# A change to a kernel

A Trainium2 kernel in Tile. Each change is traced through the code before it is run; then its result is given, and at the end why.

## The inputs

From the reference program:

~~~python
D_MODEL = 1024
BATCH = 1
SEQ = 2048
DEPTH = 1
HEAD_DIM = 64
N_Q_HEADS = 8
N_KV_HEADS = 2
Q_PER_KV = N_Q_HEADS // N_KV_HEADS
ATTN_WIDTH = N_Q_HEADS * HEAD_DIM
KV_WIDTH = N_KV_HEADS * HEAD_DIM
WINDOW = 128
ATTN_BLOCK = 128
ROPE_THETA = 10000.0
SSM_HEADS = 8
SSM_HEAD_DIM = 64
SSM_WIDTH = SSM_HEADS * SSM_HEAD_DIM
SSM_GROUPS = 2
HEADS_PER_GROUP = SSM_HEADS // SSM_GROUPS
D_STATE = 128
CONV_WIDTH = 4
CHUNK = 128
CONV_CH = SSM_WIDTH + 2 * SSM_GROUPS * D_STATE
MIX_WIDTH = ATTN_WIDTH + SSM_WIDTH
IN_PROJ = ATTN_WIDTH + 2 * KV_WIDTH + SSM_WIDTH + CONV_CH + SSM_HEADS
D_FF = -(-8 * D_MODEL // (3 * 256)) * 256
N_MOD = 6
EPS = 1e-6
kernel_name = "hymba_swa_sink_ssd_adaln_layer"
~~~

The reference program's inputs, by name, type and shape:

~~~text
x: float32 [1, 2048, 1024]
c: float32 [1, 1024]
positions: int32 [1, 2048]
w_ada: float32 [1, 1024, 6144]
b_ada: float32 [1, 6144]
norm1_w: float32 [1, 1024]
w_in: float32 [1, 1024, 2312]
conv_w: float32 [1, 4, 1024]
conv_b: float32 [1, 1024]
dt_bias: float32 [1, 8]
a_log: float32 [1, 8]
d_skip: float32 [1, 8]
attn_sinks: float32 [1, 8]
ssm_norm_w: float32 [1, 512]
w_out: float32 [1, 1024, 1024]
norm2_w: float32 [1, 1024]
w_gate_up: float32 [1, 1024, 5632]
w_down: float32 [1, 2816, 1024]
final_norm_w: float32 [1024]
~~~

## The kernel

This version passes the check below. Parts that the changes do not touch are left out, as marked.

~~~python
import math
from contextlib import ExitStack
import numpy as np
import concourse.bass as bass
import concourse.tile as tile
from concourse import mybir
from concourse.masks import make_identity
from concourse._compat import with_exitstack
F32 = mybir.dt.float32
F32R = mybir.dt.float32r
I32 = mybir.dt.int32
AF = mybir.ActivationFunctionType
ALU = mybir.AluOpType
P = 128
S = 2048
D = 1024
KT = D // P
T = 512
NB = S // T
NT = T // P
FF = 2816
NF = FF // P
G = 4
EPS = 1e-6
NEG = -1e30
RAW, SPLIT = 5, 6
TMP, M1, M2, M4 = 9, 3, 8, 4
RATIO, RATIO_UP = 1.6, 0.55
HALF = 32
ROPE_THETA = 10000.0
# ... lines 31 to 33 left out
PI_IN = float(np.nextafter(np.float32(math.pi), np.float32(0)))
ROUND = 1.5 * 2.0 ** 23
@with_exitstack
def hymba_layer(ctx, tc, xT, crow, pos, wada, vecs, rows, wq, wkv, wz, wx, wo, wgu, wd4, wd2, outT):
    nc = tc.nc
    cst = ctx.enter_context(tc.tile_pool(name="cst", bufs=1))
    wt = ctx.enter_context(tc.tile_pool(name="wt", bufs=1))
    fw = ctx.enter_context(tc.tile_pool(name="fw", bufs=1))
    mixing, projecting = ExitStack(), ExitStack()
    sb = mixing.enter_context(tc.tile_pool(name="mix", bufs=1, side="right"))
    ip = projecting.enter_context(tc.tile_pool(name="inp", bufs=1))
    pp = ctx.enter_context(tc.tile_pool(name="pp", bufs=1, space=bass.MemoryType.PSUM))
    dr = ctx.enter_context(tc.tile_pool(name="dr", bufs=1, space=bass.MemoryType.DRAM))
    def big(tag, bufs, dt=F32, pool=sb):
        return pool.tile([P, T], dt, name=tag, tag=tag, bufs=bufs)
    def pair(tag, bufs, dt=F32R, pool=sb):
        two = pool.tile([P, 2, T], dt, name=tag, tag=tag, bufs=bufs)
        return two[:, 0, :], two[:, 1, :]
    def bank(tag, bufs):
        return pp.tile([P, T], F32, name=tag, tag=tag, bufs=bufs)
    def dense():
        return bank("d", 4)
    def side_bank(i):
        return bank(("am", "at", "sm", "st")[i], 1)
    def tmp():
        return big("t", TMP, pool=fw)
    def m2(dt=F32):
        return big("m2", M2, dt)
    def m4():
        return sb.tile([P, 2, T], F32R, name="m4", tag="m4", bufs=M4)
    def m1():
        return small([P, 2 * P], "m1", M1)
    def norm_bank():
        return dense()
    def small(shape, name, bufs=2, dt=F32, pool=sb):
        return pool.tile(shape, dt, name=name, tag=name, bufs=bufs)
    def const(shape, name, dt=F32, pool=sb):
        return pool.tile(shape, dt, name=name, tag=name, bufs=1)
    vec = const([P, 116], "vec", pool=cst)
    nc.sync.dma_start(vec, vecs)
    row = const([P, 32], "row")
    nc.sync.dma_start(row, rows.broadcast_to([P, 32]))
    posi = const([P, S // P], "posi", I32, pool=ip)
    nc.sync.dma_start(posi, pos)
    csil = small([P, D], "csil", 1, pool=ip)
    nc.sync.dma_start(csil, crow.broadcast_to([P, D]))
    b_ada, n1w, n2w, fw_ = vec[:, 0:48], vec[:, 48:56], vec[:, 56:64], vec[:, 64:72]
    conv_w = vec[:, 72:104].rearrange("p (c i) -> p c i", i=4)
    conv_b, snw = vec[:, 104:112], vec[:, 112:116]
    dt_bias, a_log, d_skip, sinks = (row[:, i * 8:(i + 1) * 8] for i in range(4))
    ident = const([P, P], "ident", pool=cst)
    make_identity(nc, ident)
    ones = const([P, P], "ones", pool=cst)
    nc.gpsimd.memset(ones, 1.0)
    upper = const([P, P], "upper")
    nc.gpsimd.affine_select(out=upper, in_=ones, pattern=[[1, P]], compare_op=ALU.is_ge, fill=0.0,
                            base=0, channel_multiplier=-1)
    later_f = big("it", 3, pool=ip)[:, 0:P]
    nc.gpsimd.affine_select(out=later_f, in_=ones, pattern=[[-1, P]], compare_op=ALU.is_ge, fill=0.0,
                            base=-1, channel_multiplier=1)
# ... lines 94 to 100 left out
    nc.gpsimd.affine_select(out=amask[:, P:2 * P], in_=amask[:, P:2 * P], pattern=[[-1, P]],
                            compare_op=ALU.is_ge, fill=NEG, base=0, channel_multiplier=1)
    halo = const([P, 8, 3], "halo", pool=ip)
    nc.gpsimd.memset(halo, 0.0)
    invf = const([P, HALF], "invf", pool=ip)
    freqs = np.float32(ROPE_THETA) ** (-np.arange(HALF, dtype=np.float32) / np.float32(HALF))
    for j in range(HALF):
        nc.gpsimd.memset(invf[:, j:j + 1], float(freqs[j]))
    for i in range(2):
        cs, th = csil[:, i * T:(i + 1) * T], big("it", 3, pool=ip)
        nc.scalar.activation(th, cs, AF.Tanh, scale=0.5)
        nc.vector.scalar_tensor_tensor(cs, th, 1.0, cs, ALU.add, ALU.mult)
    mod = const([P, 48], "mod", pool=cst)
    def ada(i, tag, bufs, pool=sb):
        w = pool.tile([P, 2, T], F32, name=tag, tag=tag, bufs=bufs).rearrange("p h t -> p (h t)")
        load = nc.sync.dma_start(w, wada[i])
        dot = nc.vector.tensor_tensor_reduce(w, w, csil, 0.5, b_ada[:, i:i + 1], ALU.mult, ALU.add, mod[:, i:i + 1])
        return load, dot
    dsh = const([P, 4], "dsh", pool=cst)
    scl1 = const([P, 8], "scl1", pool=ip)
    scl2 = const([P, 8], "scl2", pool=cst)
    sh1, gate1, sh2, gate2 = (mod[:, i * 8:(i + 1) * 8] for i in (0, 2, 3, 5))
    cos = const([P, S // P, HALF], "cos", pool=ip)
    sin = const([P, S // P, HALF], "sin", pool=ip)
    def rope_tables():
        posf = const([P, S // P], "posf", pool=ip)
        nc.vector.tensor_copy(posf, posi)
        ang = big("it", 3, pool=ip)
        ang3 = ang.rearrange("p (t j) -> p t j", j=HALF)
        nc.vector.tensor_tensor(ang3, posf.unsqueeze(2).broadcast_to([P, S // P, HALF]),
                                invf.unsqueeze(1).broadcast_to([P, S // P, HALF]), ALU.mult)
        for dst, turn in ((sin, 0.0), (cos, 0.25)):
            k, r = big("it", 3, pool=ip), big("it", 3, pool=ip)
            nc.vector.tensor_scalar(k, ang, 1.0 / (2 * math.pi), turn, ALU.mult, ALU.add)
            nc.vector.tensor_scalar(k, k, ROUND, None, ALU.add)
            nc.vector.tensor_scalar(k, k, ROUND, turn, ALU.subtract, ALU.subtract)
            nc.vector.scalar_tensor_tensor(r, k, -TWO_PI_1, ang, ALU.mult, ALU.add)
            nc.vector.scalar_tensor_tensor(r, k, -TWO_PI_2, r, ALU.mult, ALU.add)
            nc.vector.scalar_tensor_tensor(r, k, -TWO_PI_3, r, ALU.mult, ALU.add)
            nc.vector.tensor_scalar(r, r, PI_IN, -PI_IN, ALU.min, ALU.max)
            nc.scalar.activation(dst.rearrange("p t j -> p (t j)"), r, AF.Sin)
    def rsqrt(y, ms, n, eng=nc.vector):
        scr = small([P, 3, 8], "rsq", 1, pool=cst)
        a, b, xh = (scr[:, i, :n] for i in range(3))
        nc.vector.tensor_scalar(a.bitcast(I32), ms.bitcast(I32), 1, None, ALU.logical_shift_right)
        nc.vector.tensor_scalar(y.bitcast(I32), a.bitcast(I32), -1.0, float(0x5F3759DF), ALU.mult, ALU.add)
        if eng is nc.gpsimd:
            eng.tensor_scalar(xh, ms, -0.5, 0.0, ALU.mult, ALU.add)
            for _ in range(3):
                eng.tensor_tensor(a, y, y, ALU.mult)
                eng.tensor_tensor(b, a, xh, ALU.mult)
                eng.tensor_scalar(a, b, 1.0, 1.5, ALU.mult, ALU.add)
                eng.tensor_tensor(y, a, y, ALU.mult)
            return
        for _ in range(3):
            nc.vector.tensor_tensor(a, y, y, ALU.mult)
            nc.vector.scalar_tensor_tensor(b, a, -0.5, ms, ALU.mult, ALU.mult)
            nc.vector.scalar_tensor_tensor(y, b, 1.5, y, ALU.add, ALU.mult)
# ... lines 159 to 161 left out
        split.last = nc.vector.tensor_tensor(lo, x, hi.bitcast(F32), ALU.subtract)
        return hi, lo
    turn = [0]
    def weight(src, n=T, share=False):
        raw = wt.tile([P, 528], F32, name="raw", tag="raw", bufs=RAW)
        two = wt.tile([P, 2, 528], F32R, name="w", tag="w", bufs=SPLIT)
        hi, lo = two[:, 0, :n], two[:, 1, :n]
        nc.sync.dma_start(raw[:, :n], src)
        nc.scalar.activation(hi, raw[:, :n], AF.Copy)
        turn[0] += share
        eng = nc.vector if share and turn[0] % 3 == 0 else nc.gpsimd
        eng.tensor_tensor(lo, raw[:, :n], hi.bitcast(F32), ALU.subtract)
        return hi, lo
    def mm3(out, ahi, alo, bhi, blo, first, last):
        nc.tensor.matmul(out, ahi, bhi, start=first, stop=False)
        nc.tensor.matmul(out, ahi, blo, start=False, stop=False)
        nc.tensor.matmul(out, alo, bhi, start=False, stop=last)
    def square_into(acc, x, first, eng=nc.gpsimd, tmp=tmp):
        if first:
            nc.scalar.activation(acc, x, AF.Square)
        else:
            sq = tmp()[:, 0:x.shape[1]]
            nc.scalar.activation(sq, x, AF.Square)
            eng.tensor_tensor(acc, acc, sq, ALU.add)
    def rstd(acc, eng=nc.vector, st=None):
        st, n = norm_bank() if st is None else st, acc.shape[1] // P
        for t in range(n):
            nc.tensor.matmul(st[:, 2 * t:2 * t + 2], acc[:, t * P:(t + 1) * P], ones[:, 0:2], start=True, stop=True)
        ms = small([P, NT], "ms", 2, pool=cst)[:, 0:n]
        nc.vector.tensor_scalar(ms, st[:, 0:2 * n].rearrange("p (t k) -> p t k", k=2)[:, :, 0], 1.0 / D, EPS,
                                ALU.mult, ALU.add)
        y = small([P, NT], "rstd", 5, pool=cst)[:, 0:n]
        rsqrt(y, ms, n, eng)
        return y
    def spread(y, eng=nc.vector, bc=None):
        dg, n = tmp(), y.shape[1]
        for t in range(n):
            spread.last = eng.tensor_scalar(dg[:, t * P:(t + 1) * P], ident, y[:, t:t + 1], 0.0, ALU.mult, ALU.add)
        bc = (norm_bank() if bc is None else bc)[:, 0:n * P]
        nc.tensor.matmul(bc, ones, dg[:, 0:n * P], start=True, stop=True)
        return bc
    def modulated(x, bc, scale, shift):
        h = tmp()
        nc.vector.scalar_tensor_tensor(h, x, scale, bc, ALU.mult, ALU.mult)
        hi, lo = pair("hl", 8, pool=ip)
        nc.scalar.activation(hi, h, AF.Identity, bias=shift)
        nc.vector.scalar_tensor_tensor(lo, h, shift, hi.bitcast(F32), ALU.add, ALU.subtract)
        return hi, lo
    def load_x(b, d):
        x = tmp()
        load_x.last = nc.sync.dma_start(x, xT[b, d])
        return x
    def norm1(b, h):
        acc = tmp()
        for d in range(KT):
            square_into(acc, load_x(b, d), d == 0)
        yield
        bc = spread(rstd(acc))
        yield
        for d in range(KT):
            h.append(modulated(load_x(b, d), bc, scl1[:, d:d + 1], sh1[:, d:d + 1]))
    q_d = [dr.tile([P, T], F32, name=f"q{t}") for t in range(S // P)]
    z_d = [dr.tile([P, T], F32, name=f"z{t}") for t in range(S // P)]
    kv_d = [dr.tile([P, 2 * P], F32, name=f"kv{t}") for t in range(S // P)]
    xs_d = [dr.tile([8, P, T], F32, name=f"xs{b}") for b in range(NB)]
    dt_of = {}
    def in_proj(b, h, after_first=None):
        dt_of[b] = small([P, NT, 8], "dt", 3)
        def tokens(srcs, n, toks):
            per = 2 if n == 256 else 1
            banks = [dense() for _ in range(len(toks) // per)]
            plan = [(i, t, banks[i // per][:, i % per * n:i % per * n + n]) for i, t in enumerate(toks)]
            for kp in range(KT // 2):
                whi, wlo = weight(srcs[kp], 2 * n)
                for e in range(2):
                    k, cs = 2 * kp + e, slice(e * n, (e + 1) * n)
                    for i, t, out in plan:
                        ts = slice(t * P, (t + 1) * P)
                        mm3(out, h[k][0][:, ts], h[k][1][:, ts], whi[:, cs], wlo[:, cs],
                            k == 0 and i % per == 0, k == KT - 1 and i % per == per - 1)
            return [(t, out) for _, t, out in plan]
        def tokens_by_k():
            qb = [dense() for _ in range(NT)]
            kvb = [side_bank(i) for i in range(NT)]
            for kp in range(KT // 2):
                with tc.issue_after(ready.ins):
                    ws = [weight(wq[0][kp], 512), weight(wq[1][kp], 512), weight(wkv[kp], 528)]
                for e in range(2):
                    k = 2 * kp + e
                    for t in range(NT):
                        ts = slice(t * P, (t + 1) * P)
                        for c in range(2):
                            cs = slice(e * 256, e * 256 + 256)
                            mm3(qb[t][:, c * 256:c * 256 + 256], h[k][0][:, ts], h[k][1][:, ts],
                                ws[c][0][:, cs], ws[c][1][:, cs], k == 0 and c == 0, k == KT - 1 and c == 1)
                        cs = slice(e * 264, e * 264 + 264)
                        mm3(kvb[t][:, 0:264], h[k][0][:, ts], h[k][1][:, ts], ws[2][0][:, cs], ws[2][1][:, cs],
                            k == 0, k == KT - 1)
            return ([(t, qb[t][:, c * 256:c * 256 + 256]) for c in range(2) for t in range(NT)],
                    [(t, kvb[t]) for t in range(NT)])
        def rope(dst, src, heads, gt):
            s4 = src.rearrange("p (h two j) -> p h two j", two=2, j=HALF)
            d4 = dst.rearrange("p (h two j) -> p h two j", two=2, j=HALF)
            tm = big("it", 3, pool=ip)[:, :heads * 64]
            t4 = tm.rearrange("p (h two j) -> p h two j", two=2, j=HALF)
            c = cos[:, gt, :].unsqueeze(1).broadcast_to([P, heads, HALF])
            s = sin[:, gt, :].unsqueeze(1).broadcast_to([P, heads, HALF])
            for i in range(2):
                nc.vector.tensor_tensor(d4[:, :, i, :], s4[:, :, i, :], c, ALU.mult)
                nc.vector.tensor_tensor(t4[:, :, i, :], s4[:, :, 1 - i, :], s, ALU.mult)
            for i, op in ((0, ALU.subtract), (1, ALU.add)):
                nc.gpsimd.tensor_tensor(d4[:, :, i, :], d4[:, :, i, :], t4[:, :, i, :], op)
        every = range(NT)
        def put_q(part, got):
            for t, ps in got:
                q = small([P, 256], "sq", 2, pool=ip)
                rope(q, ps, 4, b * NT + t)
                nc.sync.dma_start(q_d[b * NT + t][:, part * 256:part * 256 + 256], q)
        def put_kv(got):
            for t, ps in got:
                kv = small([P, 2 * P], "skv", 2, pool=ip)
                rope(kv[:, 0:P], ps[:, 0:P], 2, b * NT + t)
                nc.scalar.copy(kv[:, P:2 * P], ps[:, P:2 * P])
                nc.vector.tensor_tensor(dt_of[b][:, t, :], ps[:, 2 * P:2 * P + 8], dt_bias, ALU.add)
                nc.sync.dma_start(kv_d[b * NT + t], kv)
        def keys_values():
            for half in range(2):
                put_kv(tokens(wkv, 264, (2 * half, 2 * half + 1)))
                yield
        if b == 0:
            got_q, got_kv = tokens_by_k()
            after_first()
            put_q(0, got_q[:4])
            put_q(1, got_q[4:])
            put_kv(got_kv)
            yield
        else:
            for part in range(2):
                put_q(part, tokens(wq[part], 256, every))
                yield
            yield from keys_values()
        for c in range(8):
            ps = dense()
            for half in range(2):
                whi, wlo = weight(wx[c, half])
                for i in range(4):
                    k = 4 * half + i
                    ws = slice(i * P, (i + 1) * P)
                    mm3(ps, whi[:, ws], wlo[:, ws], h[k][0], h[k][1], k == 0, k == KT - 1)
            cin = small([P, T + 3], "cin", 2, pool=ip)
            nc.gpsimd.tensor_copy(cin[:, 0:3], halo[:, c, :])
            nc.scalar.copy(cin[:, 3:T + 3], ps)
# ... lines 314 to 331 left out
    spill = [dr.tile([8, P, T], F32, name=f"mix{b}") for b in range(NB)]
    mid = [dr.tile([8, P, T], F32, name=f"mid{b}") for b in range(NB)]
# ... lines 334 to 341 left out
        scr = m1()
# ... lines 343 to 346 left out
        nc.scalar.activation(u, u, AF.Exp, scale=-1.0)
# ... lines 348 to 359 left out
        alo = small([P, NT, 8], "alo", 1)
        nc.vector.tensor_copy(ahi, a)
        nc.vector.tensor_tensor(alo, a, ahi.bitcast(F32), ALU.subtract)
        ps = bank("st", 1)
# ... lines 364 to 369 left out
    def bc64(v):
        return v.unsqueeze(2).broadcast_to([P, 8, 64])
    def by_head(x):
        return x.rearrange("p (h d) -> p h d", d=64)
    def attentions(b):
        held = []
        def values_of(sms, slots, t):
            got = {}
            def one(j):
                if j == 0:
                    got["out"] = m2()
                if j % 2 == 0:
                    got["pT"] = [m4().rearrange("p h t -> p (h t)").rearrange("p (b j k) -> p b j k", b=4, j=2)
                                 for _ in range(2)]
                transposed(sms[j], got["pT"], len(slots), j % 2)
                if j % 2:
                    values(got["out"], got["pT"], slots, j // 2)
                if j == 3:
                    nc.sync.dma_start(spill[b][0:4, :, t * P:(t + 1) * P].rearrange("c p t -> p c t"),
                                      got["out"].rearrange("p (c t) -> p c t", c=4))
            return [lambda j=j: one(j) for j in range(4)]
        for t in range(NT):
            gt = b * NT + t
            q, kv = m2(), m1()
            nc.sync.dma_start(kv, kv_d[gt])
            nc.sync.dma_start(q, q_d[gt])
            slot = gt % 2
            slots = [slot] if gt == 0 else [1 - slot, slot]
            ps = bank("at", 1)
            nc.tensor.transpose(ps[:, 0:P], kv[:, 0:P], ident)
            for r in range(2):
                rs = slice(r * 64, (r + 1) * 64)
                nc.scalar.copy(k_ring[rs, 0, slot, r, :], ps[rs, 0:P])
                nc.vector.tensor_tensor(k_ring[rs, 1, slot, r, :], ps[rs, 0:P],
                                        k_ring[rs, 0, slot, r, :].bitcast(F32), ALU.subtract)
            ps = bank("at", 1)
            for j in range(4):
                nc.tensor.transpose(ps[:, j * P:(j + 1) * P], q[:, j * P:(j + 1) * P], ident)
            qT = m4()
            qhi, qlo = qT[:, 0, :], qT[:, 1, :]
            nc.scalar.activation(qhi, ps, AF.Copy, scale=0.125)
            nc.vector.scalar_tensor_tensor(qlo, ps, 0.125, qhi.bitcast(F32), ALU.mult, ALU.subtract)
            st = small([P, 4, 8], "ast", 1)
            yield
            sms = []
            for j in range(4):
                if held:
                    held.pop(0)()
                sms.append(scores(st, qhi, qlo, slots, j))
                if j % 2:
                    yield
            load_values(kv, slot)
            probabilities(st, sms, slots)
            held = values_of(sms, slots, t)
            yield
        for last in held:
            last()
        yield
    def load_values(kv, slot):
# ... lines 429 to 432 left out
        nc.gpsimd.tensor_tensor(vlo, v, vhi.bitcast(F32), ALU.subtract)
    def scores(st, qhi, qlo, slots, j):
        mx = st[:, 0, :]
        ns = len(slots)
# ... lines 437 to 439 left out
        for i, slot in enumerate(slots):
# ... lines 441 to 448 left out
        return sm
    def probabilities(st, sms, slots):
        mx, nm, den, es = (st[:, i, :] for i in range(4))
        ns = len(slots)
# ... lines 453 to 464 left out
        ps = bank("at", 1)
# ... lines 466 to 468 left out
        ps = ps[:, :2 * P * ns].rearrange("p (b k) -> p b k", k=P)
# ... lines 470 to 474 left out
        for s, slot in enumerate(slots):
# ... lines 476 to 481 left out
    def ssd(b, sp, t, gt, dst):
        dt, ahi, alo, ex = sp
        ts = slice(t * P, (t + 1) * P)
# ... lines 485 to 489 left out
        ps = bank("st", 1)
# ... lines 491 to 496 left out
        ps = bank("st", 1)
# ... lines 498 to 501 left out
        ps = bank("st", 1)
# ... lines 503 to 508 left out
        ms = []
# ... lines 510 to 543 left out
        st = bank("sm", 1)
# ... lines 545 to 551 left out
        else:
            nc.vector.tensor_copy(new, st)
        carry["state"] = new
        yield
        nc.vector.scalar_tensor_tensor(y, y, 0.5, z, ALU.mult, ALU.mult)
        ss = small([P, 2], "ss", 1)
        o = m2()
        for g in range(2):
            nc.scalar.activation(o[:, g * 256:(g + 1) * 256], y[:, g * 256:(g + 1) * 256], AF.Square, accum_out=ss[:, g:g + 1])
        nc.vector.tensor_scalar(ss, ss, 1.0 / 256, EPS, ALU.mult, ALU.add)
        rs = small([P, 2], "rs", 2)
        rsqrt(rs, ss, 2, nc.gpsimd)
        for g in range(2):
            gs = slice(g * 256, (g + 1) * 256)
            nc.scalar.activation(y[:, gs], y[:, gs], AF.Copy, scale=rs[:, g:g + 1])
        ps = bank("st", 1)
        for c in range(4):
            nc.tensor.transpose(ps[:, c * P:(c + 1) * P], y[:, c * P:(c + 1) * P], ident)
        o3 = o.rearrange("p (c t) -> p c t", c=4)
        for c in range(4):
            nc.scalar.activation(o3[:, c, :], ps[:, c * P:(c + 1) * P], AF.Copy, scale=snw[:, c:c + 1])
        nc.sync.dma_start(dst[4:8, :, ts].rearrange("c p t -> p c t"), o3)
        yield
    def ssds(b):
        sp = steps(b)
        yield
        gens = [ssd(b, sp, t, b * NT + t, spill[b]) for t in range(NT)]
        next(gens[0])
        yield
        for t in range(NT):
            for _ in range(3):
                next(gens[t])
                yield
            if t + 1 < NT:
                next(gens[t + 1])
                yield
            drain(gens[t])
            yield
    def out_proj(b, y_of, pool, bank_of, norm=None):
        mix = []
        for c in range(KT):
            m = tmp()
            nc.sync.dma_start(m, spill[b][c])
            mix.append(split(m, pair("mo", 8, pool=pool)))
            if c % 4 == 3:
                yield
        acc = tmp()
        for c in range(KT):
            ps = bank_of(c)
            for half in range(2):
                whi, wlo = weight(wo[c, half])
                for i in range(4):
                    k = 4 * half + i
                    ws = slice(i * P, (i + 1) * P)
                    mm3(ps, whi[:, ws], wlo[:, ws], mix[k][0], mix[k][1], k == 0, k == KT - 1)
            x = tmp()
            nc.sync.dma_start(x, xT[b, c])
            nc.vector.scalar_tensor_tensor(x, ps, gate1[:, c:c + 1], x, ALU.mult, ALU.add)
            nc.sync.dma_start(mid[b][c], x)
            square_into(acc, x, c == 0)
            yield
        y_of[b] = rstd(acc, st=norm and norm())
        yield
    act_d = [dr.tile([NF, 2, P, T], F32, name=f"act{s}") for s in range(2)]
# ... lines 616 to 618 left out
        eng = nc.vector if flip[0] % 2 else nc.gpsimd
        eng.tensor_tensor(lo, x, hi.bitcast(F32), ALU.subtract)
    def halves(x, eng):
        two = wt.tile([P, 2, 528], F32R, name="w", tag="w", bufs=SPLIT)
        hi, lo = two[:, 0, 0:T], two[:, 1, 0:T]
        nc.scalar.activation(hi, x, AF.Copy)
        eng.tensor_tensor(lo, x, hi.bitcast(F32), ALU.subtract)
        return hi, lo
    def load_w(src):
        raw = wt.tile([P, 528], F32, name="raw", tag="raw", bufs=RAW)[:, 0:T]
        nc.sync.dma_start(raw, src)
        return raw
    def operands(s, ops, bp, banks):
        bc = [spread(y_of[2 * s + j], bc=banks[j]) for j in range(2)]
        for n in ("b11", "b21", "b22", "t1", "t2", "t3", "t4"):
            ops[n] = []
        yield
        for k in range(4):
            h = {}
            for i in range(2):
                for j in range(2):
                    d = k + 4 * i
                    x = tmp()
                    nc.sync.dma_start(x, mid[2 * s + j][d])
                    nc.vector.scalar_tensor_tensor(x, x, scl2[:, d:d + 1], bc[j], ALU.mult, ALU.mult)
                    h[i, j] = x
            sh = [sh2[:, k + 4 * i:k + 4 * i + 1] for i in range(2)]
            for name, i, j in (("b11", 0, 0), ("b21", 1, 0), ("b22", 1, 1)):
                hi, lo = pair("b", 28, pool=bp)
                nc.scalar.activation(hi, h[i, j], AF.Identity, bias=sh[i])
                nc.vector.scalar_tensor_tensor(lo, h[i, j], sh[i], hi.bitcast(F32), ALU.add, ALU.subtract)
                ops[name].append((hi, lo))
            def keep(name, x):
                hi, lo = pair("b", 28, pool=bp)
                nc.scalar.activation(hi, x, AF.Copy)
                nc.gpsimd.tensor_tensor(lo, x, hi.bitcast(F32), ALU.subtract)
                ops[name].append((hi, lo))
            t1, t3 = tmp(), h[0, 1]
            nc.vector.tensor_tensor(t1, h[0, 1], h[0, 0], ALU.subtract)
            keep("t1", t1)
            nc.vector.scalar_tensor_tensor(t3, h[1, 1], dsh[:, k:k + 1], h[0, 1], ALU.add, ALU.subtract)
            keep("t3", t3)
            t2, t4 = h[1, 1], h[1, 0]
            nc.vector.scalar_tensor_tensor(t2, h[0, 0], sh[0], t3, ALU.add, ALU.add)
            keep("t2", t2)
            nc.vector.scalar_tensor_tensor(t4, h[1, 0], sh[1], t2, ALU.add, ALU.subtract)
            keep("t4", t4)
            yield
    def product(out, a, b, first):
        for k in range(4):
            ks = slice(k * P, (k + 1) * P)
            ahi, alo = a[0][:, ks], a[1][:, ks]
            bhi, blo = b[k]
            nc.tensor.matmul(out, ahi, bhi, start=first and k == 0, stop=False, skip_group_check=True)
            nc.tensor.matmul(out, ahi, blo, start=False, stop=False, skip_group_check=True)
            nc.tensor.matmul(out, alo, bhi, start=False, stop=k == 3, skip_group_check=True)
    def quad(s, f, ops, banks):
        a11, a21, a22, a12 = (load_w(wgu[f, u, half]) for u, half in ((0, 0), (1, 0), (1, 1), (0, 1)))
        w11 = halves(a11, nc.vector)
        s1, s2, s3, s4 = (big("s", 3, pool=fw) for _ in range(4))
        nc.gpsimd.tensor_tensor(s1, a21, a22, ALU.add)
        nc.gpsimd.tensor_tensor(s2, s1, a11, ALU.subtract)
        ws2 = halves(s2, nc.gpsimd)
        ws1 = halves(s1, nc.vector)
        nc.gpsimd.tensor_tensor(s3, a11, a21, ALU.subtract)
        ws3 = halves(s3, nc.gpsimd)
        w12 = halves(a12, nc.vector)
        nc.gpsimd.tensor_tensor(s4, a12, s2, ALU.subtract)
        ws4 = halves(s4, nc.gpsimd)
        w22 = halves(a22, nc.vector)
        pa, pb, pc, pd = banks
        u2, u3, c22 = tmp(), tmp(), tmp()
        product(pa, w11, ops["b11"], True)
        nc.scalar.activation(u2, pa, AF.Copy)
        yield
        product(pb, ws2, ops["t2"], True)
        nc.vector.tensor_tensor(u2, u2, pb, ALU.add)
        yield
        product(pc, ws1, ops["t1"], True)
        nc.scalar.activation(c22, pc, AF.Copy)
        yield
        product(pd, ws3, ops["t3"], True)
        nc.vector.tensor_tensor(u3, u2, pd, ALU.add)
        nc.gpsimd.tensor_tensor(c22, c22, u3, ALU.add)
        yield
        product(pa, w12, ops["b21"], False)
        g1, g2, c12 = tmp(), tmp(), tmp()
        nc.scalar.activation(g1, pa, AF.Tanh, scale=0.5)
        nc.vector.scalar_tensor_tensor(g1, g1, 1.0, pa, ALU.add, ALU.mult)
        yield
        product(pc, ws4, ops["b22"], False)
        nc.vector.tensor_tensor(c12, u2, pc, ALU.add)
        nc.scalar.activation(g2, c12, AF.Tanh, scale=0.5)
        nc.vector.scalar_tensor_tensor(g2, g2, 1.0, c12, ALU.add, ALU.mult)
        nc.gpsimd.tensor_tensor(g2, g2, c22, ALU.mult)
        nc.sync.dma_start(act_d[s][f, 1], g2)
        yield
        product(pd, w22, ops["t4"], False)
        nc.vector.tensor_tensor(u2, u2, pd, ALU.add)
        nc.vector.tensor_tensor(g1, g1, u2, ALU.mult)
        nc.sync.dma_start(act_d[s][f, 0], g1)
        yield
    def down(b, dn):
        x2 = [big("x2", 8, pool=dn) for _ in range(KT)]
        for c in range(KT):
            nc.sync.dma_start(x2[c], mid[b][c])
        for g in range(6):
            n = G if g < 5 else NF - 5 * G
            act = []
            for i in range(n):
                a = tmp()
                nc.sync.dma_start(a, act_d[b // 2][g * G + i, b % 2])
                hi, lo = pair("a", 8, pool=dn)
                nc.scalar.activation(hi, a, AF.Copy)
                lower(lo, a, hi)
                act.append((hi, lo))
            def columns(c, ts, w, at, sq=None):
                ps = dense()[:, ts]
                for i in range(n):
                    wc = slice(at + i * P, at + (i + 1) * P)
                    hi, lo = act[i]
                    mm3(ps, w[0][:, wc], w[1][:, wc], hi[:, ts], lo[:, ts], i == 0, i == n - 1)
                x = x2[c][:, ts]
                nc.vector.scalar_tensor_tensor(x, ps, gate2[:, c:c + 1], x, ALU.mult, ALU.add)
                if sq is not None:
                    square_into(sq[:, ts], x, c == 0, nc.gpsimd, tmp)
            if g < 5:
                for c in range(KT):
                    columns(c, slice(0, T), halves(load_w(wd4[g, c]), nc.gpsimd if c % 2 else nc.vector), 0)
                    yield
            else:
                ws = [halves(load_w(wd2[c]), nc.gpsimd if c % 2 else nc.vector) for c in range(4)]
                parts = 2 if b == NB - 1 else 1
                acc = tmp()
                for part in range(parts):
                    ts = slice(part * T // parts, (part + 1) * T // parts)
                    for c in range(KT):
                        columns(c, ts, ws[c // 2], c % 2 * n * P, acc)
                        yield
                    bc = spread(rstd(acc[:, ts], st=side_bank(2)), bc=side_bank(3))
                    for d in range(KT):
                        x = x2[d][:, ts]
                        nc.vector.scalar_tensor_tensor(x, x, fw_[:, d:d + 1], bc, ALU.mult, ALU.mult)
                        (nc.scalar if b == NB - 1 and d % 2 else nc.sync).dma_start(outT[b, d][:, ts], x)
    def drain(side):
        for _ in side:
            pass
    def first_norm():
        accs, h, x0 = [tmp(), tmp()], [], []
        for d in range(KT):
            if d % 2 == 0:
                x0.extend(pair("mo", 8, F32, pool=ip))
            x = x0[d]
            nc.sync.dma_start(x, xT[0, d])
            square_into(accs[d % 2], x, d < 2, nc.gpsimd if d % 2 else nc.vector)
        acc = accs[0]
        nc.vector.tensor_tensor(acc, acc, accs[1], ALU.add)
        ps = spread(rstd(acc, nc.gpsimd), nc.gpsimd)
        ready = spread.last
        bc = tmp()
        nc.scalar.copy(bc, ps)
        for d in range(KT):
            ada(8 + d, "mo", 8, ip)
            nc.vector.scalar_tensor_tensor(scl1[:, d:d + 1], mod[:, 8 + d:9 + d], 1.0, n1w[:, d:d + 1],
                                           ALU.add, ALU.mult)
            last = ada(d, "mo", 8, ip)
            if d == 3:
                mark = last[1]
            h.append(modulated(x0[d], bc, scl1[:, d:d + 1], sh1[:, d:d + 1]))
        return h, ready, last, mark
    h, ready, (last_load, last_dot), mark = first_norm()
    def after_first():
        with tc.issue_after(mark.ins):
            rope_tables()
    nc.scalar.activation(neg_a, a_log, AF.Exp)
    nc.vector.tensor_scalar(neg_a, neg_a, -1.0, None, ALU.mult)
    nc.vector.tensor_scalar(vec[:, 72:112], vec[:, 72:112], 0.5, None, ALU.mult)
    def rest_of_ada(after_load):
        for i in (*range(16, 24), *range(32, 40), *range(24, 32), *range(40, 48)):
            with tc.issue_after(after_load.ins), tc.issue_after(in_proj.last.ins):
                ada(i, "aw", 1, ip)
            if i == 39:
                nc.vector.scalar_tensor_tensor(scl2, mod[:, 32:40], 1.0, n2w, ALU.add, ALU.mult)
            if i == 31:
                nc.vector.tensor_tensor(dsh, sh2[:, 4:8], sh2[:, 0:4], ALU.subtract)
            yield
        nc.vector.tensor_scalar(gate2, gate2, 0.5, None, ALU.mult)
        yield
    y_of, sides, due, ada_rest = {}, [], [0.0], None
    def beside(main, ratio):
        for i, _ in enumerate(main):
            yield i
            if ada_rest is not None:
                next(ada_rest, None)
            due[0] += ratio
            while due[0] >= 1.0:
                due[0] -= 1.0
                while sides and next(sides[0], sides) is sides:
                    sides.pop(0)
    def finish(last):
        while last in sides:
            if next(sides[0], sides) is sides:
                sides.pop(0)
    def project(b, h):
        for i in beside(in_proj(b, h, after_first), RATIO):
            if i == (0 if b == 0 else 3):
                sides.append(attentions(b))
        sd = ssds(b)
        sides.append(sd)
        return sd
    ssd_of = {}
    for b in range(NB):
        ssd_of[b] = project(b, h)
        if b + 1 < NB:
            h = []
            if b == 0:
# ... lines 835 to 843 left out
    projecting.close()
    def quads(s, ops, banks):
        for f in range(NF):
            yield from quad(s, f, ops, banks(f))
    with tc.tile_pool(name="b0", bufs=1, reuse_waits="tile") as bp:
        ops = {}
        drain(operands(0, ops, bp, [dense(), dense()]))
        drain(beside(quads(0, ops, lambda f: [dense() for _ in range(4)]), RATIO_UP))
        finish(ssd_of[NB - 1])
    mixing.close()
    dn = ctx.enter_context(tc.tile_pool(name="dn", bufs=1, side="right", reuse_waits="tile"))
    with tc.tile_pool(name="op", bufs=1, reuse_waits="tile") as op:
        for b in (2, 3):
            sides.append(out_proj(b, y_of, op, lambda c: side_bank(c % 2), lambda: side_bank(2)))
        last = sides[-1]
        drain(beside(down(0, dn), 0.46))
        finish(last)
    bp = ctx.enter_context(tc.tile_pool(name="b1", bufs=1, reuse_waits="tile"))
    ops = {}
    sides.append(operands(1, ops, bp, [side_bank(0), side_bank(1)]))
    last = sides[-1]
    drain(beside(down(1, dn), 0.2))
    finish(last)
    drain(quads(1, ops, lambda f: [side_bank(i) if f % 2 else dense() for i in range(4)]))
    drain(down(2, dn))
    drain(down(3, dn))
_OUTS = [((1, S, D), "float32")]
def _layout(x, c, positions, w_ada, b_ada, norm1_w, w_in, conv_w, conv_b, dt_bias, a_log, d_skip, attn_sinks,
            ssm_norm_w, w_out, norm2_w, w_gate_up, w_down, final_norm_w):
    a = np.ascontiguousarray
    out = {}
    out["xT"] = a(x[0].T.reshape(KT, P, NB, T).transpose(2, 0, 1, 3))
    out["crow"] = a(c.reshape(1, D))
    out["pos"] = a(positions[0].reshape(S // P, P).T)
    out["wada"] = a(w_ada[0].T.reshape(48, P, D))
    cols = lambda v, n: v.reshape(n, P).T
    cw = conv_w[0].reshape(4, 8, P).transpose(2, 1, 0).reshape(P, 32)
    out["vecs"] = a(np.concatenate([cols(b_ada[0], 48), cols(norm1_w[0], 8), cols(norm2_w[0], 8),
                                    cols(final_norm_w, 8), cw, cols(conv_b[0], 8), cols(ssm_norm_w[0], 4)], axis=1))
    sk = attn_sinks[0].reshape(2, 4).T.reshape(8)
    out["rows"] = a(np.concatenate([dt_bias[0], a_log[0], d_skip[0], sk])[None])
    w = w_in[0]
    q = w[:, 0:512].reshape(D, 2, 4, 64).transpose(0, 2, 1, 3).reshape(D, 512)
    def moving(m, n):
        return m.reshape(4, 2, P, -1, n).transpose(3, 0, 2, 1, 4).reshape(-1, 4, P, 2 * n)
    out["wq"] = a(moving(q, 256))
    out["wkv"] = a(moving(np.concatenate([w[:, 512:768], w[:, 2304:2312]], axis=1), 264)[0])
    out["wz"] = a(moving(w[:, 768:1280], 256))
    def chunks(m, n):
        return m.reshape(2, 4, P, n, P).transpose(3, 0, 2, 1, 4).reshape(n, 2, P, 512)
    out["wx"] = a(chunks(w[:, 1280:2304], 8))
    wo = w_out[0]
# ... lines 896 to 903 left out
def build(nc, arrays):
    args = [nc.dram_tensor(f"in_{n}_dram", v.shape, mybir.dt.from_np(v.dtype), kind="ExternalInput").ap()
            for n, v in arrays.items()]
    out = nc.dram_tensor("out_0_dram", (NB, KT, P, T), F32, kind="ExternalOutput").ap()
# ... lines 908 to 919 left out
~~~

## The check

Each version is built for the chip and then run in the instruction-level simulator with its race detector on. The run must end, and the outputs must be finite and agree with the reference within bounds. A version can fail by a data race, a semaphore race, a deadlock, NaN or inf, wrong values, a read of memory that it has not written, or a refusal by the build. The simulator fills memory that was never written with NaN and refuses most reads of bytes that still belong to an earlier tile. Tile gives a tile its slot at its first write; tiles of one tag take their slots in the order in which the code first writes them, while other ready work may be reordered; a deadlock over slots is found when the kernel is built.

## Change 1, to the kernel above

~~~diff
--- before.py
+++ after.py
@@ -34,7 +34,7 @@
 PI_IN = float(np.nextafter(np.float32(math.pi), np.float32(0)))
 ROUND = 1.5 * 2.0 ** 23
 @with_exitstack
-def hymba_layer(ctx, tc, xT, crow, pos, wada, vecs, rows, wq, wkv, wz, wx, wo, wgu, wd4, wd2, outT):
+def hymba_layer(ctx, tc, xT, pos, wada, vecs, rows, wq, wkv, wz, wx, wo, wgu, wd4, wd2, outT):
     nc = tc.nc
     cst = ctx.enter_context(tc.tile_pool(name="cst", bufs=1))
     wt = ctx.enter_context(tc.tile_pool(name="wt", bufs=1))
@@ -69,17 +69,15 @@
         return pool.tile(shape, dt, name=name, tag=name, bufs=bufs)
     def const(shape, name, dt=F32, pool=sb):
         return pool.tile(shape, dt, name=name, tag=name, bufs=1)
-    vec = const([P, 116], "vec", pool=cst)
+    vec = const([P, 124], "vec", pool=cst)
     nc.sync.dma_start(vec, vecs)
     row = const([P, 32], "row")
     nc.sync.dma_start(row, rows.broadcast_to([P, 32]))
     posi = const([P, S // P], "posi", I32, pool=ip)
     nc.sync.dma_start(posi, pos)
-    csil = small([P, D], "csil", 1, pool=ip)
-    nc.sync.dma_start(csil, crow.broadcast_to([P, D]))
     b_ada, n1w, n2w, fw_ = vec[:, 0:48], vec[:, 48:56], vec[:, 56:64], vec[:, 64:72]
     conv_w = vec[:, 72:104].rearrange("p (c i) -> p c i", i=4)
-    conv_b, snw = vec[:, 104:112], vec[:, 112:116]
+    conv_b, snw, ccol = vec[:, 104:112], vec[:, 112:116], vec[:, 116:124]
     dt_bias, a_log, d_skip, sinks = (row[:, i * 8:(i + 1) * 8] for i in range(4))
     ident = const([P, P], "ident", pool=cst)
     make_identity(nc, ident)
@@ -106,16 +104,18 @@
     freqs = np.float32(ROPE_THETA) ** (-np.arange(HALF, dtype=np.float32) / np.float32(HALF))
     for j in range(HALF):
         nc.gpsimd.memset(invf[:, j:j + 1], float(freqs[j]))
-    for i in range(2):
-        cs, th = csil[:, i * T:(i + 1) * T], big("it", 3, pool=ip)
-        nc.scalar.activation(th, cs, AF.Tanh, scale=0.5)
-        nc.vector.scalar_tensor_tensor(cs, th, 1.0, cs, ALU.add, ALU.mult)
+    csil = const([P, 8, 2], "csil", pool=ip)
+    cth = const([P, 8], "cth", pool=ip)
+    nc.scalar.activation(cth, ccol, AF.Tanh, scale=0.5)
+    nc.vector.scalar_tensor_tensor(cth, cth, 1.0, ccol, ALU.add, ALU.mult)
+    nc.vector.tensor_scalar(csil, cth.unsqueeze(2).broadcast_to([P, 8, 2]), 0.5, None, ALU.mult)
     mod = const([P, 48], "mod", pool=cst)
-    def ada(i, tag, bufs, pool=sb):
-        w = pool.tile([P, 2, T], F32, name=tag, tag=tag, bufs=bufs).rearrange("p h t -> p (h t)")
+    def ada(i, tag, bufs, out):
+        w = ip.tile([P, 2, T], F32, name=tag, tag=tag, bufs=bufs).rearrange("p h t -> p (h t)")
         load = nc.sync.dma_start(w, wada[i])
-        dot = nc.vector.tensor_tensor_reduce(w, w, csil, 0.5, b_ada[:, i:i + 1], ALU.mult, ALU.add, mod[:, i:i + 1])
-        return load, dot
+        for k in range(KT):
+            nc.tensor.matmul(out, w[:, k * P:(k + 1) * P], csil[:, k, :], start=k == 0, stop=k == KT - 1)
+        return load
     dsh = const([P, 4], "dsh", pool=cst)
     scl1 = const([P, 8], "scl1", pool=ip)
     scl2 = const([P, 8], "scl2", pool=cst)
@@ -139,9 +139,9 @@
             nc.vector.scalar_tensor_tensor(r, k, -TWO_PI_3, r, ALU.mult, ALU.add)
             nc.vector.tensor_scalar(r, r, PI_IN, -PI_IN, ALU.min, ALU.max)
             nc.scalar.activation(dst.rearrange("p t j -> p (t j)"), r, AF.Sin)
-    def rsqrt(y, ms, n, eng=nc.vector):
-        scr = small([P, 3, 8], "rsq", 1, pool=cst)
-        a, b, xh = (scr[:, i, :n] for i in range(3))
+    def rsqrt(y, ms, n, eng=nc.vector, tag="rsq", pool=cst):
+        scr = small([P, 3, n], tag, 1, pool=pool)
+        a, b, xh = (scr[:, i, :] for i in range(3))
         nc.vector.tensor_scalar(a.bitcast(I32), ms.bitcast(I32), 1, None, ALU.logical_shift_right)
         nc.vector.tensor_scalar(y.bitcast(I32), a.bitcast(I32), -1.0, float(0x5F3759DF), ALU.mult, ALU.add)
         if eng is nc.gpsimd:
@@ -175,7 +175,7 @@
     def mm3(out, ahi, alo, bhi, blo, first, last):
         nc.tensor.matmul(out, ahi, bhi, start=first, stop=False)
         nc.tensor.matmul(out, ahi, blo, start=False, stop=False)
-        nc.tensor.matmul(out, alo, bhi, start=False, stop=last)
+        mm3.last = nc.tensor.matmul(out, alo, bhi, start=False, stop=last)
     def square_into(acc, x, first, eng=nc.gpsimd, tmp=tmp):
         if first:
             nc.scalar.activation(acc, x, AF.Square)
@@ -187,7 +187,7 @@
         st, n = norm_bank() if st is None else st, acc.shape[1] // P
         for t in range(n):
             nc.tensor.matmul(st[:, 2 * t:2 * t + 2], acc[:, t * P:(t + 1) * P], ones[:, 0:2], start=True, stop=True)
-        ms = small([P, NT], "ms", 2, pool=cst)[:, 0:n]
+        ms = small([P, NT], "ms", 1, pool=cst)[:, 0:n]
         nc.vector.tensor_scalar(ms, st[:, 0:2 * n].rearrange("p (t k) -> p t k", k=2)[:, :, 0], 1.0 / D, EPS,
                                 ALU.mult, ALU.add)
         y = small([P, NT], "rstd", 5, pool=cst)[:, 0:n]
@@ -225,7 +225,7 @@
     kv_d = [dr.tile([P, 2 * P], F32, name=f"kv{t}") for t in range(S // P)]
     xs_d = [dr.tile([8, P, T], F32, name=f"xs{b}") for b in range(NB)]
     dt_of = {}
-    def in_proj(b, h, after_first=None):
+    def in_proj(b, h):
         dt_of[b] = small([P, NT, 8], "dt", 3)
         def tokens(srcs, n, toks):
             per = 2 if n == 256 else 1
@@ -242,10 +242,8 @@
             return [(t, out) for _, t, out in plan]
         def tokens_by_k():
             qb = [dense() for _ in range(NT)]
-            kvb = [side_bank(i) for i in range(NT)]
             for kp in range(KT // 2):
-                with tc.issue_after(ready.ins):
-                    ws = [weight(wq[0][kp], 512), weight(wq[1][kp], 512), weight(wkv[kp], 528)]
+                ws = [weight(wq[c][kp], 512) for c in range(2)]
                 for e in range(2):
                     k = 2 * kp + e
                     for t in range(NT):
@@ -254,11 +252,7 @@
                             cs = slice(e * 256, e * 256 + 256)
                             mm3(qb[t][:, c * 256:c * 256 + 256], h[k][0][:, ts], h[k][1][:, ts],
                                 ws[c][0][:, cs], ws[c][1][:, cs], k == 0 and c == 0, k == KT - 1 and c == 1)
-                        cs = slice(e * 264, e * 264 + 264)
-                        mm3(kvb[t][:, 0:264], h[k][0][:, ts], h[k][1][:, ts], ws[2][0][:, cs], ws[2][1][:, cs],
-                            k == 0, k == KT - 1)
-            return ([(t, qb[t][:, c * 256:c * 256 + 256]) for c in range(2) for t in range(NT)],
-                    [(t, kvb[t]) for t in range(NT)])
+            return qb
         def rope(dst, src, heads, gt):
             s4 = src.rearrange("p (h two j) -> p h two j", two=2, j=HALF)
             d4 = dst.rearrange("p (h two j) -> p h two j", two=2, j=HALF)
@@ -289,17 +283,16 @@
                 put_kv(tokens(wkv, 264, (2 * half, 2 * half + 1)))
                 yield
         if b == 0:
-            got_q, got_kv = tokens_by_k()
-            after_first()
-            put_q(0, got_q[:4])
-            put_q(1, got_q[4:])
-            put_kv(got_kv)
+            for t, ps in enumerate(tokens_by_k()):
+                q = m2()
+                rope(q, ps, 8, t)
+                nc.sync.dma_start(q_d[t], q)
             yield
         else:
             for part in range(2):
                 put_q(part, tokens(wq[part], 256, every))
                 yield
-            yield from keys_values()
+        yield from keys_values()
         for c in range(8):
             ps = dense()
             for half in range(2):
@@ -560,7 +553,7 @@
             nc.scalar.activation(o[:, g * 256:(g + 1) * 256], y[:, g * 256:(g + 1) * 256], AF.Square, accum_out=ss[:, g:g + 1])
         nc.vector.tensor_scalar(ss, ss, 1.0 / 256, EPS, ALU.mult, ALU.add)
         rs = small([P, 2], "rs", 2)
-        rsqrt(rs, ss, 2, nc.gpsimd)
+        rsqrt(rs, ss, 2, nc.gpsimd, "rss", sb)
         for g in range(2):
             gs = slice(g * 256, (g + 1) * 256)
             nc.scalar.activation(y[:, gs], y[:, gs], AF.Copy, scale=rs[:, g:g + 1])
@@ -671,7 +664,7 @@
             bhi, blo = b[k]
             nc.tensor.matmul(out, ahi, bhi, start=first and k == 0, stop=False, skip_group_check=True)
             nc.tensor.matmul(out, ahi, blo, start=False, stop=False, skip_group_check=True)
-            nc.tensor.matmul(out, alo, bhi, start=False, stop=k == 3, skip_group_check=True)
+            mm3.last = nc.tensor.matmul(out, alo, bhi, start=False, stop=k == 3, skip_group_check=True)
     def quad(s, f, ops, banks):
         a11, a21, a22, a12 = (load_w(wgu[f, u, half]) for u, half in ((0, 0), (1, 0), (1, 1), (0, 1)))
         w11 = halves(a11, nc.vector)
@@ -718,9 +711,13 @@
         nc.vector.tensor_tensor(g1, g1, u2, ALU.mult)
         nc.sync.dma_start(act_d[s][f, 0], g1)
         yield
+    finish_of = {}
     def down(b, dn):
-        x2 = [big("x2", 8, pool=dn) for _ in range(KT)]
-        for c in range(KT):
+        x2 = []
+        def residual():
+            c = len(x2)
+            extra = c < 3 if b % 2 == 0 else 2 < c < 6
+            x2.append(big("s", 3, pool=fw) if extra else big("x2", 8, pool=dn))
             nc.sync.dma_start(x2[c], mid[b][c])
         for g in range(6):
             n = G if g < 5 else NF - 5 * G
@@ -744,22 +741,38 @@
                     square_into(sq[:, ts], x, c == 0, nc.gpsimd, tmp)
             if g < 5:
                 for c in range(KT):
+                    if g == 0:
+                        residual()
                     columns(c, slice(0, T), halves(load_w(wd4[g, c]), nc.gpsimd if c % 2 else nc.vector), 0)
+                    if g == 0 and c in (0, 2):
+                        norm_of_block_before(b)
                     yield
             else:
                 ws = [halves(load_w(wd2[c]), nc.gpsimd if c % 2 else nc.vector) for c in range(4)]
                 parts = 2 if b == NB - 1 else 1
                 acc = tmp()
+                def final(ts):
+                    y = rstd(acc[:, ts], st=side_bank(2))
+                    yield
+                    bc = spread(y, bc=side_bank(3))
+                    for d in range(KT):
+                        x = x2[d][:, ts]
+                        nc.vector.scalar_tensor_tensor(x, x, fw_[:, d:d + 1], bc, ALU.mult, ALU.mult)
+                        (nc.scalar if b == NB - 1 and d % 2 else nc.sync).dma_start(outT[b, d][:, ts], x)
+                    yield
                 for part in range(parts):
                     ts = slice(part * T // parts, (part + 1) * T // parts)
                     for c in range(KT):
                         columns(c, ts, ws[c // 2], c % 2 * n * P, acc)
                         yield
-                    bc = spread(rstd(acc[:, ts], st=side_bank(2)), bc=side_bank(3))
-                    for d in range(KT):
-                        x = x2[d][:, ts]
-                        nc.vector.scalar_tensor_tensor(x, x, fw_[:, d:d + 1], bc, ALU.mult, ALU.mult)
-                        (nc.scalar if b == NB - 1 and d % 2 else nc.sync).dma_start(outT[b, d][:, ts], x)
+                    if parts > 1:
+                        drain(final(ts))
+                    else:
+                        finish_of[b] = final(ts)
+    def norm_of_block_before(b):
+        if b - 1 in finish_of:
+            with tc.issue_after(mm3.last.ins):
+                next(finish_of[b - 1], None)
     def drain(side):
         for _ in side:
             pass
@@ -773,30 +786,29 @@
             square_into(accs[d % 2], x, d < 2, nc.gpsimd if d % 2 else nc.vector)
         acc = accs[0]
         nc.vector.tensor_tensor(acc, acc, accs[1], ALU.add)
-        ps = spread(rstd(acc, nc.gpsimd), nc.gpsimd)
-        ready = spread.last
-        bc = tmp()
-        nc.scalar.copy(bc, ps)
+        bc = spread(rstd(acc, st=side_bank(0)), bc=side_bank(1))
+        ps = side_bank(3)
+        one = const([P, 8], "one", pool=ip)
+        nc.vector.tensor_scalar(one, b_ada[:, 8:16], 1.0, None, ALU.add)
         for d in range(KT):
-            ada(8 + d, "mo", 8, ip)
-            nc.vector.scalar_tensor_tensor(scl1[:, d:d + 1], mod[:, 8 + d:9 + d], 1.0, n1w[:, d:d + 1],
-                                           ALU.add, ALU.mult)
-            last = ada(d, "mo", 8, ip)
-            if d == 3:
-                mark = last[1]
+            for i in (8 + d, d):
+                load = ada(i, "mo", 8, ps[:, 2 * i:2 * i + 2])
+            nc.vector.scalar_tensor_tensor(scl1[:, d:d + 1], ps[:, 2 * (8 + d):2 * (8 + d) + 1], one[:, d:d + 1],
+                                           n1w[:, d:d + 1], ALU.add, ALU.mult)
+            nc.vector.tensor_tensor(sh1[:, d:d + 1], ps[:, 2 * d:2 * d + 1], b_ada[:, d:d + 1], ALU.add)
             h.append(modulated(x0[d], bc, scl1[:, d:d + 1], sh1[:, d:d + 1]))
-        return h, ready, last, mark
-    h, ready, (last_load, last_dot), mark = first_norm()
-    def after_first():
-        with tc.issue_after(mark.ins):
-            rope_tables()
+        return h, load
+    rope_tables()
+    h, last_load = first_norm()
     nc.scalar.activation(neg_a, a_log, AF.Exp)
     nc.vector.tensor_scalar(neg_a, neg_a, -1.0, None, ALU.mult)
     nc.vector.tensor_scalar(vec[:, 72:112], vec[:, 72:112], 0.5, None, ALU.mult)
     def rest_of_ada(after_load):
         for i in (*range(16, 24), *range(32, 40), *range(24, 32), *range(40, 48)):
-            with tc.issue_after(after_load.ins), tc.issue_after(in_proj.last.ins):
-                ada(i, "aw", 1, ip)
+            ps = dense()[:, 0:2]
+            with tc.issue_after(after_load.ins):
+                ada(i, "aw", 1, ps)
+            nc.vector.tensor_tensor(mod[:, i:i + 1], ps[:, 0:1], b_ada[:, i:i + 1], ALU.add)
             if i == 39:
                 nc.vector.scalar_tensor_tensor(scl2, mod[:, 32:40], 1.0, n2w, ALU.add, ALU.mult)
             if i == 31:
@@ -820,8 +832,8 @@
             if next(sides[0], sides) is sides:
                 sides.pop(0)
     def project(b, h):
-        for i in beside(in_proj(b, h, after_first), RATIO):
-            if i == (0 if b == 0 else 3):
+        for i in beside(in_proj(b, h), RATIO):
+            if i == (2 if b == 0 else 3):
                 sides.append(attentions(b))
         sd = ssds(b)
         sides.append(sd)
@@ -855,16 +867,20 @@
     with tc.tile_pool(name="op", bufs=1, reuse_waits="tile") as op:
         for b in (2, 3):
             sides.append(out_proj(b, y_of, op, lambda c: side_bank(c % 2), lambda: side_bank(2)))
-        last = sides[-1]
-        drain(beside(down(0, dn), 0.46))
-        finish(last)
+        drain(beside(down(0, dn), 0.36))
+        rest = down(1, dn)
+        for _ in beside(rest, 0.8):
+            if not sides:
+                break
     bp = ctx.enter_context(tc.tile_pool(name="b1", bufs=1, reuse_waits="tile"))
     ops = {}
     sides.append(operands(1, ops, bp, [side_bank(0), side_bank(1)]))
     last = sides[-1]
-    drain(beside(down(1, dn), 0.2))
+    drain(beside(rest, 0.25))
     finish(last)
-    drain(quads(1, ops, lambda f: [side_bank(i) if f % 2 else dense() for i in range(4)]))
+    for i, _ in enumerate(quads(1, ops, lambda f: [side_bank(i) if f % 2 else dense() for i in range(4)])):
+        if i in (0, 2):
+            norm_of_block_before(2)
     drain(down(2, dn))
     drain(down(3, dn))
 _OUTS = [((1, S, D), "float32")]
@@ -873,13 +889,13 @@
     a = np.ascontiguousarray
     out = {}
     out["xT"] = a(x[0].T.reshape(KT, P, NB, T).transpose(2, 0, 1, 3))
-    out["crow"] = a(c.reshape(1, D))
     out["pos"] = a(positions[0].reshape(S // P, P).T)
-    out["wada"] = a(w_ada[0].T.reshape(48, P, D))
+    out["wada"] = a(w_ada[0].reshape(8, P, 48, P).transpose(2, 1, 0, 3).reshape(48, P, D))
     cols = lambda v, n: v.reshape(n, P).T
     cw = conv_w[0].reshape(4, 8, P).transpose(2, 1, 0).reshape(P, 32)
     out["vecs"] = a(np.concatenate([cols(b_ada[0], 48), cols(norm1_w[0], 8), cols(norm2_w[0], 8),
-                                    cols(final_norm_w, 8), cw, cols(conv_b[0], 8), cols(ssm_norm_w[0], 4)], axis=1))
+                                    cols(final_norm_w, 8), cw, cols(conv_b[0], 8), cols(ssm_norm_w[0], 4),
+                                    cols(c[0], 8)], axis=1))
     sk = attn_sinks[0].reshape(2, 4).T.reshape(8)
     out["rows"] = a(np.concatenate([dt_bias[0], a_log[0], d_skip[0], sk])[None])
     w = w_in[0]
~~~

### Trace

1. The diff in order.
- `crow` goes; `vec` grows to [P,124] with `ccol`. `csil` becomes [P,8,2] plus `cth`, both in `ip`.
- `ada` turns from a Vector reduction into eight fp32 matmuls into a PSUM slice.
- `rsqrt` takes a tag and pool; ssd uses "rss" in `sb`. Tag "ms" drops to one slot. `mm3.last` is recorded in `mm3` and in `product`.
- Block 0 projects q over four dense banks and stores 512-wide rows through `m2()`; kv goes through `keys_values`.
- `down` takes residuals lazily, three per block from tag "s" (3 slots, pool `fw`), the others from "x2" (8 slots). Its last norm becomes the generator `final`, kept in `finish_of` and run by `norm_of_block_before`.
- `first_norm` uses side banks 0, 1 and 3; `rope_tables` runs before it. `rest_of_ada` takes dense banks.
- The tail calls `norm_of_block_before(2)` inside `quads(1, ...)`. `_layout` changes `wada` and `vecs`.

2. Does the new `wada` layout suit the matmul? `reshape(8, P, 48, P).transpose(2, 1, 0, 3)` gives w[p, k*128+m] = w_ada[k*128+p, i*128+m]. The stationary slice `w[:, k * P:(k + 1) * P]` contracts over p against `csil[:, k, :]`, whose value is silu of c[k*128+p], because `cols(c[0], 8)` puts c[k*128+p] at column k. The sum over k = 0..7 is output m of chunk i. The halving once done by the 0.5 in the reduction is now in `tensor_scalar(csil, ..., 0.5, ...)`. The values agree.

3. Do sixteen groups in one bank spoil each other? For d = 0 the groups are columns 16:18 and 0:2; for d = 7, 30:32 and 14:16. Each closes at k = 7 before the next `start`. By the Trainium skill's PSUM page, a starting matmul clears bits, not data, over the bank, so finished columns remain readable. Vector reads of the bank are held apart from later matmuls by bank-level tracking. `scl1 = (ps + one) * n1w`, with `one` = b_ada + 1, is right. Each Vector operation has only one PSUM tensor input: `ps` in these, `bc` in `modulated`.

4. Are all reads of `mod` still fed? Columns 0:8 come through `sh1`; 16:48 through `rest_of_ada`; 8:16 have no printed reader left, since `scl1` reads `ps`. `ccol` lies at 116:124, outside the later halving of 72:112. How the left-out lines start `rest_of_ada` is not visible; `last_load` remains defined.

5. Block 0 projection: `rope(q, ps, 8, t)` takes 8*64 = 512 columns, and `tm` from "it" is cut to 512, its full width. Bank flags start only at k = 0, c = 0; the c = 1 columns find clear bits and overwrite. Yields are i = 0 after q, 1 and 2 after the kv halves; attentions are added at i = 2, after all four kv rows are emitted. This closes.

6. Tag "it" with `rope_tables` early: `ang`, `k` and `r` need three slots. `later_f` was already forced to give up its slot by three further "it" tiles in the old code, so its readers are emitted before. The second `k` and `r` replace finished ones. Closed by the loop itself.

7. `ms` with one slot: it is written and last read within one `rstd` call, whose `rsqrt` follows at once. The "rsq" tile with n = 4 or 2 shares a slot of the maximum size.

8. Does `out_proj` finish before pool `op` closes? `down(0)` has 48 yields, at 0.36 about 17 steps. Two `out_proj` generators take 12 calls each, 24 together. The remaining 7 take about 9 yields of block 1 at 0.8, then `if not sides: break`. `rest` stays live, since only the wrapper is closed.

9. Residual slots, block 0 to 1. Block 0 (`c < 3`) holds "s" three times and "x2" five times. Block 1 at c = 0, 1, 2 takes the three free "x2" slots. After c = 2 the second half of `final` for block 0 is emitted and reads all eight residuals. At c = 3, 4, 5 block 1 takes "s" once those reads and stores are done. The edge there points to column-2 matmuls, which need none of the c = 3 residuals. No cycle.

10. Block 1 to the second `quads`. Block 1 (`2 < c < 6`) ends holding all three slots of "s" in x2[3], x2[4] and x2[5]. Its `final` is stored unstarted: `finish_of[b] = final(ts)`. Are these slots free when `quad` wants them? `s1, s2, s3, s4 = (big("s", 3, pool=fw) ...)` are the same tag and pool. At f = 0 the write of s1, `nc.gpsimd.tensor_tensor(s1, a21, a22, ALU.add)`, is emitted before the first yield. It needs a slot that only `final` of block 1 can release, by `scalar_tensor_tensor(x, x, fw_..., bc, ...)` and the store to `outT`.

11. Can `final` run ahead of s1 by reordering? At i = 0 the edge points to the last matmul of `product(pa, w11, ...)`; w11 comes from a11, so `rstd` can run. At i = 1 the quad emits pb with ws2. At i = 2 it has emitted `product(pc, ws1, ops["t1"], True)`, and `product` now sets `mm3.last` to its last matmul. `norm_of_block_before(2)` then opens `tc.issue_after(mm3.last.ins)` around `next(finish_of[1])`, which traces the matmul of `spread` on TensorE.

12. Following the chain: release of "s" waits for the final multiplies of x2[3..5]; these wait for `bc`; the spread matmul must issue after the pc product; that product reads ws1 = `halves(s1, nc.vector)`; ws1 needs s1 written; s1 needs a slot of "s". The chain returns to its start. All three slots are held, so no free one breaks it, and the edge is explicit, so reordering cannot lift the spread matmul. This is a deadlock over slots.

13. Could block 2 or 3 add another? Block 2's residuals would take "s" after the quads, and block 3 drains `final(ts)` at once. Neither affects the cycle above.

14. Weighing: the early changes of layout, flags and projection close. The cycle in step 12 depends on no timing and is met when slots are assigned, before any simulation. The forecast is that the build reports a deadlock over tag "s" at the first quad of the second half.

Verdict before the run: it deadlocks (chance of passing: 4 in 100).

### Result

The version deadlocked.

~~~text
DeadlockException: Deadlock detected!
Tile x2_20472 (needed by I-20473, InstDMACopy from kernel.py::721) is waiting for a slot of tag 'x2' (without tag= or offset=, a tile's tag is its name) of pool 'dn' (bufs=8); all of that tag's slots are held by x2_15739, x2_15780, x2_15843, x2_16054, x2_16075, x2_20409, x2_20430, x2_20451.
Tile s_17086 (needed by I-17090, InstTensorTensor from kernel.py::672) is waiting for a slot of tag 's' (without tag= or offset=, a tile's tag is its name) of pool 'fw' (bufs=3); all of that tag's slots are held by s_15929, s_15992, s_16033.
Tile raw_17266 (needed by I-17267, InstDMACopy from kernel.py::622) is waiting for a slot of tag 'raw' (without tag= or offset=, a tile's tag is its name) of pool 'wt' (bufs=5); all of that tag's slots are held by raw_17075, raw_17077, raw_17079, raw_17081, raw_17264.
If the tiles on a line above must be live at the same time, raise bufs= for their tag or give some of them another tag.
  line 931, in kernel: build(nc, arrays)
  line 924, in build: with tile.TileContext(nc, schedule_with_timeline_sim=True) as tc:
~~~

## Trying a fix

Step 12 found this: s_17086 is `s1`; s_15929, s_15992 and s_16033 are block 1's x2[3..5]. The x2_20472 and raw_17266 lines follow from it. Both halves of block 1's `final` must precede `s1`; an edge at i = 1 still needs `s2`, through ws2.

~~~diff
--- before.py
+++ after.py
@@ -879,7 +879,7 @@
     drain(beside(rest, 0.25))
     finish(last)
-    for i, _ in enumerate(quads(1, ops, lambda f: [side_bank(i) if f % 2 else dense() for i in range(4)])):
-        if i in (0, 2):
-            norm_of_block_before(2)
+    for _ in range(2):
+        norm_of_block_before(2)
+    drain(quads(1, ops, lambda f: [side_bank(i) if f % 2 else dense() for i in range(4)]))
     drain(down(2, dn))
     drain(down(3, dn))
~~~

Both halves of block 1's `final` now follow `mm3.last` of `down(1)`, which needs no `s1`, so all three "s" slots and five "x2" slots come free. Block 2 then takes three and five; block 3 takes the three spare "x2" slots before block 2's norm frees "s". The third `next` on block 1's generator merely ends it. What remains is a race or wrong values that the failed build hid, for instance in the new `ada` matmuls. Chance of passing: 82 in 100.

The patched version passed the check.

The patched version passed, so the order before the quads and the later slot counts hold in the simulator; it was not run on a chip. The patch cures the fault. It gives up running block 1's last norm among the first products of the second `quads`. The code shows another place, both calls at i = 0, where the pa product needs no "s" slot; no run tested that.

## Why change 1 failed

The rule is Tile's: a slot comes free only after its tile's last reader, so a reader that an `issue_after` edge ties behind work needing that slot can never issue. Before change 1 no such edge existed: `down` kept its residuals in "x2" alone and ran the last norm at once, so in the printed lines "s" served only `quad`.

On a chip. The build stops while the instructions are being ordered, so no program exists and nothing reaches a chip.

On a chip. The build stops while the instructions are being ordered, so no program exists and nothing reaches a chip.

The trace in hindsight. The forecast was right. Steps 10 to 12 decided it. Step 8 miscounts: "The remaining 7". In `beside`, an exhausted generator and the first call of the next one share a step, so from an empty `due` 17 steps make 18 of the 24 calls, and 6 remain. That error does not touch the verdict. Step 4 left the start of `rest_of_ada` to left-out lines. The failed build ran none of the numerics of steps 2 to 7; the patched version keeps those lines and passed.

To carry over. When tiles whose last readers are deferred borrow another stage's tag, check whether the stage that wants those slots starts before the deferred readers are issued. Then check whether an `issue_after` edge or any other dependency puts those readers behind an instruction that needs the slots.
